# A change to a kernel

A Trainium2 kernel in raw Bass. Each change is traced through the code before it is run; then its result is given, and at the end why.

## The inputs

From the reference program:

~~~python
D_MODEL = 1024
BATCH = 1
SEQ = 256
DEPTH = 2
CTX_LEN = 256
GRID_W = 64
HEAD_DIM = 64
SSM_WIDTH = 512
SSM_GROUP = 16
SSM_GROUPS = SSM_WIDTH // SSM_GROUP
SSM_STATE = 64
DT_MIN = 0.001
DT_MAX = 0.1
GQA_HEADS = 8
GQA_KV_HEADS = 2
GQA_WIDTH = GQA_HEADS * HEAD_DIM
GQA_KV_WIDTH = GQA_KV_HEADS * HEAD_DIM
NA_HEADS = 8
NA_WIDTH = NA_HEADS * HEAD_DIM
NA_WIN_H = 8
NA_WIN_W = 16
Q_BLOCK = 128
ROPE_BASE = 10000.0
N_BRANCH = 3
IN_WIDTHS = (SSM_WIDTH, GQA_WIDTH, GQA_KV_WIDTH, GQA_KV_WIDTH, NA_WIDTH, NA_WIDTH, NA_WIDTH, N_BRANCH * D_MODEL)
IN_WIDTH = sum(IN_WIDTHS)
N_EXPERTS = 16
N_EXPERT_GROUPS = 4
EXPERTS_PER_GROUP = N_EXPERTS // N_EXPERT_GROUPS
TOP_K = 2
EXPERT_FF = 512
NORM_EPS = 1e-6
kernel_name = "hybrid_s5_gqa_natten_moe_dit"
~~~

The reference program's inputs, by name, type and shape:

~~~text
x: float32 [1, 256, 1024]
c: float32 [1, 1024]
ctx: float32 [1, 256, 1024]
c_ctx: float32 [1024]
w_mod: float32 [2, 1024, 6144]
b_mod: float32 [2, 6144]
norm1_g: float32 [2, 1024]
norm2_g: float32 [2, 1024]
w_in: float32 [2, 1024, 5888]
ssm_lam_re: float32 [2, 2, 32, 64]
ssm_lam_im: float32 [2, 2, 32, 64]
ssm_log_dt: float32 [2, 2, 32]
ssm_b_re: float32 [2, 2, 32, 64, 16]
ssm_b_im: float32 [2, 2, 32, 64, 16]
ssm_c_re: float32 [2, 2, 32, 16, 64]
ssm_c_im: float32 [2, 2, 32, 16, 64]
ssm_d: float32 [2, 512]
ssm_w_glu: float32 [2, 512, 512]
gqa_q_norm_g: float32 [2, 64]
gqa_k_norm_g: float32 [2, 64]
na_rpb: float32 [2, 8, 15, 31]
w_branch: float32 [2, 3, 512, 1024]
w_out: float32 [2, 1024, 1024]
router_w: float32 [1024, 16]
router_b: float32 [16]
moe_w_gate: float32 [2, 16, 1024, 512]
moe_w_up: float32 [2, 16, 1024, 512]
moe_w_down: float32 [2, 16, 512, 1024]
final_norm_g: float32 [1024]
~~~

## The kernel

This version passes the check below. Parts that the changes do not touch are left out, as marked.

~~~python
import math
from contextlib import ExitStack
import numpy as np
import concourse.bass as bass
from concourse import mybir
F32 = mybir.dt.float32
ALU = mybir.AluOpType
ACT = mybir.ActivationFunctionType
AX = mybir.AxisListType
P = 128
D = 1024
KD = D // P
CTX, LAT = 256, 256
NTOK = CTX + LAT
LAYERS = 2
GRID_W = 64
GRID_H = LAT // GRID_W
HD = 64
HEADS = 8
WID = 512
KW = WID // P
WIN_W = 16
RPB_ROWS, RPB_COLS = 15, 31
RPB_PAD = 2 * GRID_W - 1
NGRP, GRP, NST = 32, 16, 64
STEP = P // GRP
NCH = NTOK // STEP
# ... lines 28 to 34 stand in the diff
KF = 4
EPS = 1e-6
FAR = 1e30
# ... lines 38 to 41 left out
MOD1 = 4
# ... lines 43 to 54 left out
    at, out = 0, {}
# ... lines 56 to 60 left out
SSM, N_SSM = columns(("lre", NGRP), ("lim", NGRP), ("ldt", NGRP), ("bre", NGRP * GRP), ("bim", NGRP * GRP),
# ... lines 62 to 80 left out
def next_mod(l, q):
    return [IN_ROUND[q]] if l + 1 < LAYERS and q in IN_ROUND else []
# ... lines 83 to 89 left out
SHARED = (6, 7)
def in_loop(fill, q):
    return fill[IN_LOOP:IN_LOOP + 2] if q == 0 else fill[IN_LOOP + 1 + q:IN_LOOP + 2 + q]
# ... lines 93 to 95 left out
def slot_steps(l):
    fill = projections(l)
    mod = lambda of, n: [((of, "mr", n, half), [("mod", of, n, half)]) for half in range(2)]
    def projected(job):
        _, kind, m = (*job, 0)[:3]
# ... lines 101 to 108 left out
    for job in fill[:IN_LOOP]:
# ... lines 110 to 113 left out
        for job in in_loop(fill, q):
# ... lines 115 to 125 left out
def slot_tables(l):
    steps = slot_steps(l)
    last = {name: i for i, (_, names) in enumerate(steps) for name in names}
    at = {name: i for i, name in enumerate(dict.fromkeys(n for _, names in steps for n in names))}
    order, done, release = list(at), 0, {}
    for i, (job, names) in enumerate(steps):
        n = done
        while n < len(order) and last[order[n]] < i:
            n += 1
        release[job], done = n - done, n
        assert all(at[name] < done + RING for name in names), job
    assert done == len(order)
    return at, release
# ... lines 139 to 146 stand in the diff
    return counts
ON_SP = 2
def tile_jobs():
    names = []
    for l in range(LAYERS):
        names += [(l, "ms1"), (l, "ms1_sum")] if l == 0 else [(l, "ms1")]
        if l == 0:
            names += mod_jobs(0, range(MOD1))
        names += [(l, "u", m) for m in range(KW)]
        fill = projections(l)
        names.append(fill[0])
        for q in range(NQ + 1):
            names += [(l, "wt", q, 0), (l, "wt", q, 1)] if q < NQ else []
            names += [(l, "st", q - 1)] if q else []
# ... lines 161 to 175 stand in the diff
        for kind, *at in mix_order():
            names += [(l, "glu", *at)] if kind == "glu" else [(l, "gate", *at), (l, "br", *at)]
        names += [(l, "wo", m) for m in range(KD)]
        names += [(l, "ms2"), (l, "ms2_sum"), (l, "rt"), (l, "rt_sum")]
        names += [(l, "ht", t, n) for t in range(0 if l == 0 else CTX // P, NTOK // P) for n in range(2)]
        names += [(l, "rank")]
    names.append((LAYERS, "ms1"))
    return {n: i for i, n in enumerate(names)}
# ... lines 184 to 191 left out
    def __call__(self, ins, more=0):
# ... lines 193 to 195 left out
def spread(ap, axis, n):
    v = ap.unsqueeze(axis)
    shape = list(v.shape)
    shape[axis] = n
    return v.broadcast_to(shape)
def backbone(nc, xT, wpack, misc, ssm, dskip, rpb, const, outT):
    ctx = ExitStack()
    with ctx:
        def sb(name, shape):
            return ctx.enter_context(nc.sbuf_tensor(name, shape, F32))
        def sem(name):
            return ctx.enter_context(nc.semaphore(name))
        def sems(name, n):
            return [sem(f"{name}{i}") for i in range(n)]
        u_dram = nc.dram_tensor("u_scratch", [STEP, KW, P, NCH], F32, kind="Internal").ap()
        y_dram = nc.dram_tensor("y_scratch", [STEP, KW, P, NCH], F32, kind="Internal").ap()
# ... lines 212 to 218 left out
        qa = sb("qa", [P, KW, NTOK])
        ka = sb("ka", [P, NTOK])
# ... lines 221 to 231 left out
        qrt = sb("qrt", [P, LAT])
# ... lines 233 to 239 left out
        def cut(start, shape, parts=P):
            n = int(np.prod(shape))
            assert start + n <= ARENA, (start, shape)
            v = arena[0:parts, start:start + n]
            if len(shape) > 1:
                names = "abcd"[:len(shape)]
                v = v.rearrange(f"p ({' '.join(names)}) -> p {' '.join(names)}", **dict(zip(names, shape)))
            return v, start + n
        a0 = 0
        sm, a0 = cut(a0, [N_SSM])
        ug, a0 = cut(a0, [NGRP, NCH])
        st, a0 = cut(a0, [STEP + 1, 2, NGRP, NB])
# ... lines 252 to 258 stand in the diff
        a8s, a0 = cut(a0, [2, 2, NGRP])
        pwb, a0 = cut(a0, [2, STEP + 1, NGRP])
        a64s, a0 = cut(a0, [2, 2, NGRP])
        dsk, a0 = cut(a0, [NQ, GRP])
        up, a1 = cut(a0, [KW, STEP * NCH])
        wm, a1 = cut(a1, [2, GQ, GRP, STEP])
        wt, a1 = cut(a1, [2, GQ, P])
        wtmp, a1 = cut(a1, [GQ, GRP, STEP])
        cp, a2 = cut(a0, [2, 2 * GQ, NPOS, GRP])
        ctmp, a2 = cut(a2, [GQ, NPOS, GRP])
        zs, _ = cut(SSM["bre"].start, [(2 * STEP - 1) * GRP])
# ... lines 270 to 274 left out
        bias, a4 = cut(a3, [2, HEADS, GRID_H, GRID_W])
        probs, a5 = cut(a4, [LAG + 1, 2, NTOK])
        pt, a5 = cut(a5, [2, 2, NTOK // P, P])
        yt, a5 = cut(a5, [KW, STEP * NCH])
        mg, _ = cut(a3, [KD, NTOK])
# ... lines 280 to 316 left out
        turn_ps = ctx.enter_context(nc.psum_tensor("turn_ps", [P, 2, 512], F32))
        out_ps = ctx.enter_context(nc.psum_tensor("out_ps", [P, 2, 512], F32))
# ... lines 319 to 325 left out
        slot_in = sems("slot_in", RING)
        slot_used = sem("slot_used")
        tile_full, tile_free = sems("tile_full", BANKS), sems("tile_free", BANKS)
        turn_full, turn_free = sems("turn_full", 2), sems("turn_free", 2)
        out_full, out_free = sems("out_full", 2), sems("out_free", 2)
        dve_link, act_link, pool_link = sem("dve_link"), sem("act_link"), sem("pool_link")
        csil_zero, csil_done, mod_done = sem("csil_zero"), sem("csil_done"), sem("mod_done")
        sq_done, hx_done, h_done, h_odd = sem("sq_done"), sem("hx_done"), sem("h_done"), sem("h_odd")
# ... lines 334 to 339 stand in the diff
        pow_done, cp_done, zd_done, tm_in = sem("pow_done"), sem("cp_done"), sem("zd_done"), sem("tm_in")
        qsq_done, qnorm_done, rope_done = sem("qsq_done"), sem("qnorm_done"), sem("rope_done")
        bias_in = sem("bias_in")
# ... lines 343 to 345 left out
        twin_in, rest_in = sems("twin_in", RING), sems("rest_in", RING)
        spread_out, filled, hot_done = sem("spread_out"), sem("filled"), sem("hot_done")
        first_full, first_done = sem("first_full"), sem("first_done")
        per_block = lambda name: [sem(f"{name}_{l}") for l in range(LAYERS)]
# ... lines 350 to 357 left out
        rows_in = sems("rows_in", NTOK // P)
# ... lines 359 to 365 left out
        def c(name):
            return con[:, CON[name]]
        def s_(name):
            return sm[:, SSM[name]]
        def bank(job):
            return tile_ps[:, JOB[job] % BANKS, :]
        def wait_full(eng, job, beyond=0):
            n = JOB[job]
            eng.wait_ge(tile_full[n % BANKS], n // BANKS + 1 + beyond)
        def wait_taken(eng, job, beyond=0):
            n = JOB[job]
            eng.wait_ge(tile_free[n % BANKS], n // BANKS + 1 + beyond)
        def wait_bank(pe, job, beyond=0):
            n = JOB[job]
            if n >= BANKS:
                pe.wait_ge(tile_free[n % BANKS], n // BANKS + beyond)
        def full(job, ins):
            ins.then_inc(tile_full[JOB[job] % BANKS], 1)
        def free(job, ins):
            ins.then_inc(tile_free[JOB[job] % BANKS], 1)
# ... lines 386 to 402 left out
        mod_order = [(k[0], k[2]) for k in JOB if k[1:2] == ("mr",)]
        n_before = [0, len(pairs[0])]
        sq_before = [0, KD, 2 * KD, (2 + NTOK // P) * KD, (3 + NTOK // P) * KD]
        n_spread = [2 * NTOK // P, 2 * NTOK // P + 2 * LAT // P]
        block = ctx.enter_context(nc.Block())
        @block.sync
        def _(sp):
            sp.dma_start(con[:], const_dram).then_inc(const_in, 16)
            sp.dma_start(mis[:], misc.rearrange("l p n -> p l n")).then_inc(const_in, 16)
            sp.dma_start(x[:], xT.rearrange("(k p) n -> p k n", p=P)).then_inc(const_in, 16)
# ... lines 413 to 418 stand in the diff
                    sp.wait_ge(down_full[l - 1], before(sp, NEXP - SHELVES) * 2)
                for n in range(RING):
                    load(ring[:, n, :], slot_in[n], first + n)
                at = RING
                def next_slots(to):
                    for n in range(at, to):
                        sp.wait_ge(slot_used, base + n - RING + 1)
                        load(ring[:, n % RING, :], slot_in[n % RING], first + n)
# ... lines 427 to 437 stand in the diff
                sp.wait_ge(glu_done, (l + 1) * KW)
                for n in range(RING):
# ... lines 440 to 442 left out
                for n in range(RING):
                    held = (n_static - 1 - n) // RING * RING + n
                    sp.wait_ge(slot_used, base + held + 1)
                    load(ring[:, n, :], slot_in[n], first + n_static + n)
                wait_full(sp, (l, "wo", KD - 1))
                for n in range(N_EARLY[l], N_READY[l]):
                    load(rest_of[l][n], rest_in[n], first + n_static + 2 * RING + n)
                if N_READY[l] < RING:
                    sp.wait_ge(spread_out, 16 * n_spread[l])
                    sp.wait_ge(hrow_ready[l], 2)
                    for n in range(N_READY[l], RING):
                        load(rest_of[l][n], rest_in[n], first + n_static + 2 * RING + n)
                sp.wait_ge(route_done, l + 1)
                for e in range(SHELVES, NEXP):
                    last = before(sp, e - 1 if e == NEXP - 1 else e - SHELVES + 1)
                    for n in range(RING):
                        if n == 0:
                            sp.wait_ge(gu_full[l], last * GU_STEPS[l])
                        if n == 4:
                            sp.wait_ge(down_full[l], last * DOWN_STEPS[l])
                        load(shelf_slots(l, e)[n], shelf_in(l, e, n)[0], first + n_static + e * RING + n)
            for m in range(KD):
                sp.wait_ge(fin_done, m + 1)
                sp.dma_start(outT[m * P:(m + 1) * P, :], h[:, m, CTX:]).then_inc(stored, 16)
            sp.wait_ge(stored, 16 * KD)
        @block.tensor
        def _(pe):
            def mm(out, lhsT, rhs, start=True, stop=True):
                return nc.tensor.matmul(out, lhsT, rhs, start=start, stop=stop)
# ... lines 472 to 479 left out
            def product(job, terms, out=None, begin=True, end=True):
                if begin:
                    wait_bank(pe, job)
                out = bank(job) if out is None else out
                for k, (lhsT, rhs) in enumerate(terms):
                    ins = mm(out, lhsT, rhs, k == 0, k == len(terms) - 1)
                    if k == 0 and begin:
                        begin_job(job, ins)
                if end:
                    full(job, ins)
# ... lines 490 to 518 left out
            def modulation_columns(l, n):
                wait_taken(pe, (l, "mr", n))
# ... lines 521 to 541 left out
            def experts_on_chip(l):
# ... lines 543 to 596 left out
                for n, v in enumerate((place_diag, part_diag)):
                    pe.wait_ge(diag_done, n + 1)
                    mm(tile_ps[:, 2 + n, :], c("model_mean"), v).then_inc(spread_full, 1)
# ... lines 600 to 622 left out
            for l in range(LAYERS):
# ... lines 624 to 645 left out
                fill = projections(l)
                projection(fill[0], c0)
                for q in range(NQ + 1):
# ... lines 649 to 657 left out
                    if q:
# ... lines 659 to 664 left out
                        for g in range(GQ):
                            for r in range(2):
                                ins = mm(bank(job)[:, (r * GQ + g) * NCH:(r * GQ + g + 1) * NCH], wt[:, r, g, :],
                                         ug[:, o * GQ + g, :])
                        full(job, ins)
                    if q < NQ - 1:
                        projection(fill[1 + q], c0)
                for job in fill[NQ:IN_LOOP]:
                    projection(job, c0)
                def late_modulation(q):
                    modulation_columns(l, MOD1 + q - 1)
                    for n in next_mod(l, q):
# ... lines 677 to 682 stand in the diff
                        o = q - 1
                        fwd, bwd = out_ps[:, 0, :], out_ps[:, 1, :]
                        if l * NQ + o:
                            pe.wait_ge(y_free, l * NQ + o)
                        pe.wait_ge(tm_in, 16 * GQ * (l * NQ + o + 1))
                        pe.wait_ge(carried, l * NQ + o + 1)
                        for g in range(GQ):
                            G = o * GQ + g
                            cols = slice(g * NCH, (g + 1) * NCH)
# ... lines 692 to 718 stand in the diff
                        product((l, "qk_ms", q), [(c("head_mean"), qsq[:, t:])], bank((l, "qk_ms", q))[:, t:])
                    for n in next_mod(l, q):
                        modulation_columns(l + 1, n)
                    for job in in_loop(fill, q):
# ... lines 723 to 734 stand in the diff
                        wait_taken(pe, (l, kind, m))
                for n in range(len(us) + LAG + 1):
                    if n < len(us):
                        br, i, q0, nk = us[n]
                        qq, kk = (qa[:, i], ka[:, :]) if br == 0 else (qn[:, i], kn[:, i])
# ... lines 740 to 921 left out
        def _(act):
            A = nc.scalar.activation
            link = Link(act, act_link)
            def copy(job, out, src):
                wait_full(act, job)
                free(job, nc.scalar.copy(out, src))
# ... lines 928 to 934 left out
            def modulate(nn, which, c0):
                for k in range(KD):
                    act.wait_ge(hx_done, nn * KD + k + 1)
                    for s in range(c0 // CTX, 1 if c0 == 0 and k % 2 else 2):
                        ins = A(h[:, k, s * CTX:(s + 1) * CTX], h[:, k, s * CTX:(s + 1) * CTX], ACT.Identity,
                                scale=amuls[:, nn // 2, which, k, s:s + 1],
                                bias=mods[:, nn // 2, 3 * which, k, s:s + 1])
# ... lines 942 to 947 left out
            def copy_projection(job, c0):
# ... lines 949 to 958 left out
                elif kind == "kn":
                    copy(job, kn[:, m, :], bank(job))
                else:
                    copy(job, vn[:, m, :], bank(job))
# ... lines 963 to 965 left out
            def trigonometry(l):
                act.wait_ge(trig_in, 2 * l + 1)
                A(t8[:, 1], t8[:, 1], ACT.Exp).then_inc(trig_out, 1)
# ... lines 969 to 981 stand in the diff
                if m == 0:
                    for i in range(KW):
                        wait_taken(act, (l, "qa", i))
                    wait_taken(act, (l, "ka"))
                else:
                    wait_full(act, (l, "qk_ms", m - 1))
                A(qsq[:, t:], src, ACT.Square).then_inc(qsq_done, 1)
# ... lines 989 to 991 left out
            def experts_on_chip(l):
                def copy_rows_in(r):
                    act.wait_ge(row_full, r + 1)
                    nc.scalar.copy(hrow1, tile_ps[:, 1, 0:256]).then_inc(hrow_ready[l], 1)
# ... lines 996 to 1000 left out
                with act.Fori(0, before(act, NEXP)) as r:
# ... lines 1002 to 1004 left out
                    nc.scalar.copy(hidT1.rearrange("p f n -> p (f n)"), tile_ps[:, 2, 0:4 * BS1]).then_inc(hidT_done[l], 1)
                    copy_rows_in(r + 2)
                    act.wait_ge(down_full[l], r + 1)
                    nc.scalar.copy(ysb1, tile_ps[:, 3, 0:256]).then_inc(y_taken[l], 1)
                for k in range(KD):
                    act.wait_ge(moe_done, l * NTOK // P * KD + k + 1)
                    A(h[:, k, CTX:], x[:, k, CTX:], ACT.Square).then_inc(sq_done, 1)
# ... lines 1012 to 1015 left out
            for l in range(LAYERS):
# ... lines 1017 to 1039 left out
                act.dma_start(ug, u_dram.rearrange("j t (a g) c -> (t a) j (g c)", g=NGRP)).then_inc(ug_in, 16)
                fill = projections(l)
                copy_projection(fill[0], c0)
                for q in range(NQ + 1):
                    for r in range(2 if q < NQ else 0):
                        job = (l, "wt", q, r)
                        wait_full(act, job)
                        if q:
                            wait_full(act, (l, "st", q - 1))
                        free(job, nc.scalar.copy(wt[:, r].rearrange("p g n -> p (g n)"), bank(job)))
                    if q < NQ - 1:
                        copy_projection(fill[1 + q], c0)
                for job in fill[NQ:IN_LOOP]:
                    copy_projection(job, c0)
                head_squares(l, 0, c0)
                for q in range(NQ + 1):
# ... lines 1056 to 1063 stand in the diff
                        for g in range(GQ - ON_SP):
                            act.dma_start(tm[:, q % 2, g], lag_rows(g)).then_inc(tm_in, 16)
                    if q == NQ:
                        for n in next_mod(l, q):
                            copy_rows(l + 1, n)
                    if q < NQ:
                        for n in next_mod(l, q):
# ... lines 1071 to 1079 left out
                act.wait_ge(y_free, (l + 1) * NQ)
                act.dma_start(y_dram.rearrange("j t (a g) c -> (j t a) g c", g=NGRP), ug).then_inc(y_out, 16)
                us = pairs[l]
                for n in range(len(us) + LAG + 2):
                    if n < len(us):
                        N, nk = n_before[l] + n, us[n][3]
                        for half in range(2):
# ... lines 1087 to 1090 left out
                            free((l, "sc", n, half),
                                 A(probs[:, N % (LAG + 1), half, 0:nk], bank((l, "sc", n, half))[:, 0:nk], ACT.Exp,
                                   bias=smx[:, 0, at:at + 1], accum_out=smx[:, 1, at:at + 1]))
                    if LAG <= n < len(us) + LAG:
                        N, nk = n_before[l] + n - LAG, us[n - LAG][3]
# ... lines 1096 to 1113 stand in the diff
                for t in range(KW):
                    src = yt[:, t].rearrange("p (j c) -> p c j", j=STEP)[:, c0 // STEP:, :]
                    A(z[:, t, c0:].rearrange("p (c j) -> p c j", j=STEP), src, ACT.Gelu_apprx_tanh)\
# ... lines 1117 to 1119 left out
                for n, (kind, *at) in enumerate(order):
# ... lines 1121 to 1141 left out
                nc.scalar.copy(hrow[:, 512:D], first_bank[0][BS:P]).then_inc(first_done, 1)
                act.wait_ge(first_full, 2 * l + 2)
                act.wait_ge(turned_in[l], 1)
                nc.scalar.copy(hrow[:, 512:D], first_bank[1][BS:P]).then_inc(hrow_ready[l], 1)
                act.wait_ge(route_done, l + 1)
                act.wait_ge(filled, 32)
                with act.Fori(0, before(act, NEXP)) as r:
# ... lines 1149 to 1157 left out
                    nc.scalar.copy(ysb, y_bank).then_inc(y_taken[l], 1)
# ... lines 1159 to 1167 left out
                for n, t in enumerate(range(c0 // P, NTOK // P)):
                    act.wait_ge(rows_in[t], 32 * (l + 1 if t >= CTX // P else 1))
# ... lines 1170 to 1174 left out
        def into_steps(dve, link, l, q):
            job = (l, "st", q)
            gs = slice(q * GQ, (q + 1) * GQ)
# ... lines 1178 to 1186 left out
        def _(dve):
            link = Link(dve, dve_link)
            TT, TS, STT, CP = dve.tensor_tensor, dve.tensor_scalar, dve.scalar_tensor_tensor, dve.tensor_copy
            def angles(l):
# ... lines 1191 to 1200 left out
                TS(th, th, PI_BELOW, -PI_BELOW, ALU.min, ALU.max).then_inc(trig_in, 1)
            def discretise(l):
# ... lines 1203 to 1229 left out
                bre, bim = (s_(k).rearrange("p (g h) -> p g h", h=GRP) for k in ("bre", "bim"))
                nrb, nib = spread(nr, 2, GRP), spread(ni, 2, GRP)
                tb = wtmp.rearrange("p a b c -> p (a b c)")[:, 0:NGRP * GRP].rearrange("p (g h) -> p g h", h=GRP)
                link(TT(bb[:, 0], bre, nrb, ALU.mult))
                link(TT(tb, bim, nib, ALU.mult))
                link(TT(bb[:, 0], bb[:, 0], tb, ALU.subtract))
                link(TT(bb[:, 1], bim, nrb, ALU.mult))
                link(TT(tb, bre, nib, ALU.mult))
# ... lines 1238 to 1245 stand in the diff
                    fr, fi = spread(v[:, 0, n], 1, n), spread(v[:, 1, n], 1, n)
                    tp = sst.rearrange("p a b g n -> p (a b g n)")[:, 0:n * NGRP].rearrange("p (n g) -> p n g", n=n)
                    link(TT(v[:, 0, hi], v[:, 0, lo], fr, ALU.mult))
                    link(TT(tp, v[:, 1, lo], fi, ALU.mult))
                    link(TT(v[:, 0, hi], v[:, 0, hi], tp, ALU.subtract))
                    link(TT(v[:, 1, hi], v[:, 0, lo], fi, ALU.mult))
                    link(TT(tp, v[:, 1, lo], fr, ALU.mult))
# ... lines 1253 to 1262 stand in the diff
                            link(ins)
            def both_parts(v, re, im):
                link(CP(v[:, 0], spread(re, 1, 2)))
                link(TS(v[:, 1, 0], im, -1.0, None, ALU.mult))
                link(CP(v[:, 1, 1], im))
            def carry_powers():
                both_parts(a8s, pw[:, 0, STEP], pw[:, 1, STEP])
                link(dve.memset(pwb[:, 0, 0], 1.0))
                link(dve.memset(pwb[:, 1, 0], 0.0))
                link(CP(pwb[:, :, 1], pw[:, :, STEP]))
# ... lines 1273 to 1276 left out
                link(TT(tmp[1], now[:, ::-1], factors[1], ALU.mult))
                link(TT(nxt, nxt, tmp[0], ALU.add))
                link(TT(nxt, nxt, tmp[1], ALU.add))
# ... lines 1280 to 1293 stand in the diff
                for j in range(1, STEP):
                    step(st[:, j + 1], st[:, j], factors, [sst[:, k] for k in range(2)])
                readout_rows(l, 0)
# ... lines 1297 to 1299 left out
            def readout_part(q):
                gs = slice(q * GQ, (q + 1) * GQ)
                tmp = sst.rearrange("p a b g n -> p (a b g n)")[:, 0:GQ * NPOS * GRP]
                tmp = tmp.rearrange("p (g n h) -> p g n h", g=GQ, n=NPOS)
                pv = [spread(pws[:, r, :, gs].rearrange("p n g -> p g n"), 3, GRP) for r in range(2)]
# ... lines 1305 to 1308 left out
                TT(out, out, tmp, ALU.subtract).then_inc(cp_other, 1)
            def carry_in(q):
                gs = slice(q * GQ, (q + 1) * GQ)
# ... lines 1312 to 1337 left out
            def route(l, c0):
# ... lines 1339 to 1410 left out
                if l:
                    CP(place1, rt[:, R_ROW:R_ROW + 2, t0:, 0]).then_inc(place_step, 1)
                    TS(tab[:, 1:NEXP + 1], total, 1.0 / bs, None, ALU.mult).then_inc(route_done, 1)
                    return
                link(CP(rows[:, :, t0:], rt[:, R_ROW:R_ROW + 2, t0:, 0]))
                TS(tab[:, 1:NEXP + 1], total, 1.0 / bs, None, ALU.mult).then_inc(route_done, 1)
# ... lines 1417 to 1425 left out
            def experts_on_chip(l):
# ... lines 1427 to 1430 left out
                def join_marks(r):
                    dve.wait_ge(place_step, 2 * r + 2)
                    TT(hot1, at_slot[:, 0], at_slot[:, 1], ALU.add).then_inc(hot_done, 1)
                    TS(place1, place1, float(BS1), None, ALU.subtract).then_inc(place_step, 1)
                def turned(r):
                    dve.wait_ge(turned_in[l], r + 1)
                    CP(hsT1.rearrange("p a n -> p (a n)"), tile_ps[:, 1, 256:512]).then_inc(hsT_done[l], 1)
                CP(slot1, c("slot")).then_inc(share_step, 1)
# ... lines 1439 to 1448 left out
                with dve.Fori(0, before(dve, NEXP)) as r:
# ... lines 1450 to 1458 left out
                    TS(slot1, slot1, float(BS1), None, ALU.add).then_inc(share_step, 1)
# ... lines 1460 to 1463 left out
                for k in range(KD):
                    xt = x[:, k, CTX:]
# ... lines 1466 to 1471 stand in the diff
                wait_full(dve, job)
                free(job, TT(v, bank(job)[:, 0:8].rearrange("p (t s) -> p t s", s=2),
                             spread(mis[:, l, MISC["bmod"]][:, 4 * n:4 * n + 4], 2, 2), ALU.add))
                for last, which, since in ((MOD1 - 1, 0, 0), (NMOD - 1, 1, MOD1)):
                    if n == last:
                        for i in range(since, n + 1):
                            wait_taken(dve, (l, "mc", i))
                        gain = spread(mis[:, l, MISC[("n1", "n2")[which]]], 2, 2)
# ... lines 1480 to 1482 left out
            for l in range(LAYERS):
# ... lines 1484 to 1498 left out
                def copy_input(m):
                    job = (l, "u", m)
                    wait_full(dve, job)
                    free(job, CP(up[:, m].rearrange("p (j c) -> p j c", j=STEP)[:, ::-1],
                                 bank(job).rearrange("p (c j) -> p j c", j=STEP)))
                for m in range(KW - 1):
                    copy_input(m)
                for q in range(NQ):
# ... lines 1507 to 1513 stand in the diff
                    link(TT(wm[:, 0], wm[:, 0], wtmp, ALU.subtract))
                    link(TT(wm[:, 1], pv[0], bv[1], ALU.mult))
                    link(TT(wtmp, pv[1], bv[0], ALU.mult))
# ... lines 1517 to 1528 left out
                wait_taken(dve, (l, "st", NQ - 1))
                scan_blocks(l)
                for q in range(NQ + 1):
                    if q in SHARED:
                        dve.wait_ge(cp_other, l * len(SHARED) + SHARED.index(q) + 1)
# ... lines 1534 to 1539 left out
                    if q:
                        o = q - 1
                        v = ug[:, o * GQ:(o + 1) * GQ].rearrange("p g c -> p (g c)")
                        dve.wait_ge(y_full, l * NQ + o + 1)
                        link(CP(v, out_ps[:, 1, 0:GQ * NCH]))
                        TT(v, v, out_ps[:, 0, 0:GQ * NCH], ALU.add).then_inc(y_free, 1)
                    if 0 < q < NQ:
                        modulation_block(l, MOD1 + q - 1)
                    for n in next_mod(l, q):
                        modulation_block(l + 1, n)
# ... lines 1550 to 1555 stand in the diff
                        n = l * (KW + 1) + q + 1
# ... lines 1557 to 1570 stand in the diff
                        br, i, q0, nk = us[n]
                        N = n_before[l] + n
                        for half in range(2):
                            job = (l, "sc", n, half)
                            wait_full(dve, job)
                            if br == 1 and q0 >= CTX:
                                v = bank(job)[:, CTX:NTOK]
                                b = bias[:, (q0 - CTX) // P, 2 * i + half].rearrange("p r c -> p (r c)")
# ... lines 1579 to 1593 left out
                    if 0 <= part < 2:
                        dve.wait_ge(bias_in, 16 * GRID_H * (l + 1))
# ... lines 1596 to 1600 left out
                for n, (kind, *at) in enumerate(mix_order()):
# ... lines 1602 to 1609 left out
                    wait_taken(dve, (l, "gate", hf, b, m))
# ... lines 1611 to 1642 left out
                def copy_rows_in(r):
                    dve.wait_ge(turned_in[l], r + 1)
                    CP(hsT.rearrange("p k n -> p (k n)"), rows_bank).then_inc(hsT_done[l], 1)
                dve.wait_ge(first_full, 2 * l + 1)
                CP(hrow[:, 0:512], first_bank[0][0:BS]).then_inc(first_done, 1)
                copy_rows_in(0)
                dve.wait_ge(first_full, 2 * l + 2)
                CP(hrow[:, 0:512], first_bank[1][0:BS]).then_inc(hrow_ready[l], 1)
# ... lines 1651 to 1656 left out
                def add_rows(n):
# ... lines 1658 to 1660 left out
                    for k in range(KD):
                        xt = x[:, k, t * P:(t + 1) * P]
                        STT(xt, (turn_ps, out_ps)[n % 2][:, k // 4, k % 4 * P:(k % 4 + 1) * P],
                            mod[:, 5, k, t * P // CTX:t * P // CTX + 1], xt, ALU.mult, ALU.add).then_inc(moe_done, 1)
# ... lines 1665 to 1678 left out
        def _(pool):
# ... lines 1680 to 1691 left out
            for l in range(LAYERS):
                modulate_odd(2 * l, 0)
                pool.wait_ge(pow_done, l + 1)
                wait_full(pool, (l, "st", NQ - 1))
                wait_full(pool, (l, "wt", NQ - 1, 1))
                cre, cim = (s_(k).rearrange("p (g h) -> p g h", h=GRP) for k in ("cre", "cim"))
                for q in range(NQ):
                    gs = slice(q * GQ, (q + 1) * GQ)
                    if q >= 2:
                        pool.wait_ge(y_full, l * NQ + q - 1)
                    pv = [spread(pws[:, r, :, gs].rearrange("p n g -> p g n"), 3, GRP) for r in range(2)]
# ... lines 1703 to 1706 left out
                    if q in SHARED:
                        TT(o0, o0, ctmp, ALU.add).then_inc(cp_done, 1)
                    else:
# ... lines 1710 to 1712 left out
                        TT(o1, o1, ctmp, ALU.subtract).then_inc(cp_done, 1)
                    pool.wait_ge(cp_done, l * NQ + q + 1)
# ... lines 1715 to 1752 left out
                with pool.Fori(2, n_blocks + 1) as r:
                    pool.wait_ge(turned_in[l], r)
                    pool.dma_start(hrow, sorted_in[bass.ds(r * BS, BS)]).then_inc(hrow_in[l], 16)
# ... lines 1756 to 1764 left out
def constants(c, c_ctx, router_w, router_b, final_norm_g):
# ... lines 1766 to 1770 left out
    rot = np.zeros((P, P), np.float32)
# ... lines 1772 to 1840 left out
def kernel(x, c, ctx, c_ctx, w_mod, b_mod, norm1_g, norm2_g, w_in,
# ... lines 1842 to 1865 left out
    rpb = np.zeros((LAYERS, HEADS, RPB_ROWS, RPB_PAD), f32)
# ... lines 1867 to 1880 left out
~~~

## The check

Each version is built for the chip and then run in the instruction-level simulator with its race detector on. The run must end, and the outputs must be finite and agree with the reference within bounds. A version can fail by a data race, a semaphore race, a deadlock, NaN or inf, wrong values, a read of memory that it has not written, or a refusal by the build. The simulator fills memory that was never written with NaN and refuses most reads of bytes that still belong to an earlier tile.

## Change 1, to the kernel above

~~~diff
--- before.py
+++ after.py
@@ -28,7 +28,7 @@
 NCC = CTX // STEP
 GQ = 4
 NQ = NGRP // GQ
-NPOS = STEP + 2
+NPOS = STEP + 1
 NB = NCH // STEP
 NEXP, EGRP = 16, 4
 EXP_GROUPS = NEXP // EGRP
@@ -139,8 +139,8 @@
 def used_before_round(l):
     fill, counts, done, q = projections(l), [], 0, 0
     for job, _ in slot_steps(l):
-        while q < NQ and (job[1:] in [("mr", n, 0) for n in [MOD1 + q]] or
-                          job in in_loop(fill, q) or (job[0] == l + 1 and job[2] in next_mod(l, q))):
+        while q <= NQ and (job[1:] in [("mr", n, 0) for n in [MOD1 + q]] or job[1] == "gate" or
+                           job in in_loop(fill, q) or (job[0] == l + 1 and job[2] in next_mod(l, q))):
             counts.append(done)
             q += 1
         done += RELEASE[l].get(job, 0)
@@ -161,15 +161,14 @@
             names += fill[1 + q:2 + q] if q < NQ - 1 else []
         names += fill[NQ:IN_LOOP]
         for q in range(NQ + 1):
-            names += [(l, "z", q, 0), (l, "z", q, 1)] if q < NQ else []
             late = [(l, "mc", MOD1 + q - 1)] if q else []
             late += [(l + 1, "mr", n) for n in next_mod(l, q)]
             names += late
+            names += [(l, "rope", q - 1)] if 0 < q <= KW + 1 else []
             names += [(l, "qk_ms", q)] if q <= KW else []
             names += [(l + 1, "mc", n) for n in next_mod(l, q)]
             names += in_loop(fill, q)
             names += [(l, "mr", MOD1 + q)] if q < NQ else []
-            names += [(l, "rope", q)] if q <= KW else []
         n_pairs = len(attention_pairs(l))
         for u in range(n_pairs + LAG + 1):
             names += [(l, "sc", u, 0), (l, "sc", u, 1)] if u < n_pairs else []
@@ -252,7 +251,7 @@
         bb, a0 = cut(a0, [2, NGRP, GRP])
         pw, a0 = cut(a0, [2, STEP + 1, NGRP])
         into = st[:, STEP]
-        pww, a0 = cut(a0, [2, STEP, NGRP])
+        pww, a0 = cut(a0, [2, NGRP, STEP])
         pws, a0 = cut(a0, [2, NPOS, NGRP])
         t8, a0 = cut(a0, [12, NGRP])
         sst, a0 = cut(a0, [2, 2, NGRP, NB])
@@ -334,6 +333,7 @@
         ssm_in = sem("ssm_in")
         u_out, ug_in, y_out, y_in = sem("u_out"), sem("ug_in"), sem("y_out"), sem("y_in")
         wm_done, carried = sem("wm_done"), sem("carried")
+        z_full, z_free = sems("z_full", 2), sems("z_free", 2)
         y_full, y_free = sem("y_full"), sem("y_free")
         trig_in, trig_out = sem("trig_in"), sem("trig_out")
         cp_other = sem("cp_other")
@@ -413,6 +413,13 @@
             def load(dst, arrived, n):
                 src = wpack[n].rearrange("p (k n) -> p k n", k=dst.shape[1]) if len(dst.shape) == 3 else wpack[n] if isinstance(n, int) else wpack[bass.ds(n, 1)].rearrange("a p n -> (a p) n")
                 sp.dma_start(dst, src).then_inc(arrived, 16)
+            def load_bias(l, r):
+                line = (l * GRID_H + r) * HEADS * GRID_H
+                sp.dma_start(
+                    bias[(r % 2) * GRID_W:(r % 2 + 1) * GRID_W, r // 2].rearrange("p h r c -> p (h r) c"),
+                    bass.AP(tensor=rpb.tensor, offset=line * GRID_W * RPB_PAD + GRID_W - 1,
+                            ap=[[RPB_PAD - 1, GRID_W], [GRID_W * RPB_PAD, HEADS * GRID_H], [1, GRID_W]]))\
+                    .then_inc(bias_in, 16)
             for l in range(LAYERS):
                 first, n_static, base = FIRST[l], N_STATIC[l], USED[l]
                 if l:
@@ -427,11 +434,20 @@
                     return to
                 for q, used in enumerate(used_before_round(l)):
                     at = next_slots(min(used + RING, n_static))
+                    if q == NQ:
+                        break
                     sp.wait_ge(zd_done, 2 * (l * NQ + q + 1))
                     if q >= 2:
                         sp.wait_ge(y_full, l * NQ + q - 1)
                     for g in range(GQ - ON_SP, GQ):
                         sp.dma_start(tm[:, q % 2, g], lag_rows(g)).then_inc(tm_in, 16)
+                sp.wait_ge(y_free, (l + 1) * NQ)
+                for r in range(GRID_H):
+                    load_bias(l, r)
+                sp.wait_ge(y_out, 16 * (l + 1))
+                for t in range(KW):
+                    sp.dma_start(yt[:, t].rearrange("p (j c) -> p j c", j=STEP),
+                                 y_dram[:, t].rearrange("j p c -> p j c")).then_inc(y_in, 16)
                 next_slots(n_static)
                 for o in range(2):
                     sp.wait_ge(out_free[o], (l + 1) * KW)
@@ -677,6 +693,21 @@
                         modulation(l + 1, n, l)
                 lower, upper = slice(0, NST), slice(NST, P)
                 for q in range(NQ + 1):
+                    if q < NQ:
+                        pe.wait_ge(cp_done, l * NQ + q + 1)
+                        if q in SHARED:
+                            pe.wait_ge(cp_other, l * len(SHARED) + SHARED.index(q) + 1)
+                        if l * NQ + q:
+                            for n in range(2):
+                                pe.wait_ge(z_free[n], l * NQ + q)
+                        for r in range(2):
+                            for g in range(GQ):
+                                at_q = (q % 2) * GQ + g
+                                for n, (d, lags) in enumerate(((lower, slice(0, STEP)), (upper, slice(1, NPOS)))):
+                                    ins = mm(turn_ps[:, n][32 * g:32 * g + GRP, 0:P], bb[d, r, q * GQ + g, :],
+                                             cp[d, r, at_q, lags].rearrange("p a b -> p (a b)"), r == 0, r == 1)
+                                    if (g, r) == (GQ - 1, 1):
+                                        ins.then_inc(z_full[n], 1)
                     if q == NQ:
                         late_modulation(q)
                     if q:
@@ -692,27 +723,19 @@
                             for d, to in ((lower, fwd), (upper, bwd)):
                                 mm(to[:, cols], tm[d, o % 2, g, :], ug[d, G, :], True, False)
                             for r in range(2):
-                                co = cp[:, r, (o % 2) * GQ + g, 1:STEP + 1].rearrange("p a b -> p (a b)")
-                                mm(fwd[:, cols], co[lower], st[lower, 0:STEP, r, G].rearrange("p j b -> p b j"), False, r == 1)
-                                s = st[upper, 0:STEP, r, G].rearrange("p j (a b) -> p a b j", a=2)[:, :, ::-1, ::-1]
-                                b = mm(bwd[:, cols], co[upper], s, False, r == 1)
-                        b.then_inc(y_full, 1)
-                    if q < NQ:
-                        pe.wait_ge(cp_done, l * NQ + q + 1)
-                        if q in SHARED:
-                            pe.wait_ge(cp_other, l * len(SHARED) + SHARED.index(q) + 1)
-                        for n in range(2):
-                            wait_bank(pe, (l, "z", q, n))
-                        for r in range(2):
-                            for g in range(GQ):
-                                at_q = (q % 2) * GQ + g
-                                for n, (d, lags) in enumerate(((lower, slice(0, STEP)), (upper, slice(2, NPOS)))):
-                                    ins = mm(bank((l, "z", q, n))[32 * g:32 * g + GRP, 0:P], bb[d, r, q * GQ + g, :],
-                                             cp[d, r, at_q, lags].rearrange("p a b -> p (a b)"), r == 0, r == 1)
-                                    if (g, r) == (GQ - 1, 1):
-                                        full((l, "z", q, n), ins)
+                                at_o = (o % 2) * GQ + g
+                                co = [cp[d, r, at_o, lags].rearrange("p a b -> p (a b)")
+                                      for d, lags in ((lower, slice(1, NPOS)), (upper, slice(0, STEP)))]
+                                mm(fwd[:, cols], co[0], st[lower, 0:STEP, r, G].rearrange("p j b -> p b j"), False, r == 1)
+                                back = st[upper, 0:STEP, r, G].rearrange("p j (a b) -> p a b j", a=2)[:, :, ::-1, ::-1]
+                                ins = mm(bwd[:, cols], co[1], back, False, r == 1)
+                        ins.then_inc(y_full, 1)
                     if 0 < q < NQ:
                         late_modulation(q)
+                    if 0 < q <= KW + 1:
+                        pe.wait_ge(qnorm_done, l * (KW + 1) + q)
+                        v = qa[:, q - 1, CTX:] if q - 1 < KW else ka[:, CTX:]
+                        product((l, "rope", q - 1), [(c("rot"), v)], bank((l, "rope", q - 1))[:, 0:LAT])
                     if q <= KW:
                         t = c0 if q < KW else 0
                         pe.wait_ge(qsq_done, l * (KW + 1) + q + 1)
@@ -723,12 +746,9 @@
                         projection(job, c0)
                     if q < NQ:
                         modulation(l, MOD1 + q, l)
-                    if q <= KW:
-                        pe.wait_ge(qnorm_done, l * (KW + 1) + q + 1)
-                        v = qa[:, q, CTX:] if q < KW else ka[:, CTX:]
-                        product((l, "rope", q), [(c("rot"), v)], bank((l, "rope", q))[:, 0:LAT])
                 us = pairs[l]
-                pe.wait_ge(y_free, (l + 1) * NQ)
+                for taken in (y_free, *z_free):
+                    pe.wait_ge(taken, (l + 1) * NQ)
                 pe.wait_ge(rope_done, (l + 1) * (KW + 1))
                 for m in range(KW):
                     for kind in ("qn", "kn", "vn"):
@@ -969,13 +989,6 @@
                 act.wait_ge(trig_in, 2 * l + 2)
                 A(t8[:, 4], t8[:, 2], ACT.Sin).then_inc(trig_out, 1)
                 A(t8[:, 5], t8[:, 2], ACT.Sin, scale=0.5).then_inc(trig_out, 1)
-            def load_bias(l, r):
-                line = (l * GRID_H + r) * HEADS * GRID_H
-                act.dma_start(
-                    bias[(r % 2) * GRID_W:(r % 2 + 1) * GRID_W, r // 2].rearrange("p h r c -> p (h r) c"),
-                    bass.AP(tensor=rpb.tensor, offset=line * GRID_W * RPB_PAD + GRID_W - 1,
-                            ap=[[RPB_PAD - 1, GRID_W], [GRID_W * RPB_PAD, HEADS * GRID_H], [1, GRID_W]]))\
-                    .then_inc(bias_in, 16)
             def head_squares(l, m, c0):
                 t = c0 if m < KW else 0
                 src = qa[:, m, t:] if m < KW else ka[:, t:]
@@ -1056,8 +1069,8 @@
                     if q < NQ:
                         if q:
                             act.wait_ge(tm_in, 16 * GQ * (l * NQ + q))
-                        job = (l, "z", q, 0)
-                        copy(job, zs[:, (STEP - 1) * GRP:], bank(job)[:, 0:P])
+                        act.wait_ge(z_full[0], l * NQ + q + 1)
+                        nc.scalar.copy(zs[:, (STEP - 1) * GRP:], turn_ps[:, 0, 0:P]).then_inc(z_free[0], 1)
                         act.wait_ge(zd_done, 2 * (l * NQ + q + 1))
                         if q >= 2:
                             act.wait_ge(y_full, l * NQ + q - 1)
@@ -1096,18 +1109,11 @@
                         act.wait_ge(turn_full[1], N + 1)
                         nc.scalar.copy(pt[:, N % 2, 1, 0:nk // P].rearrange("p t n -> p (t n)"), turn_ps[:, 1, 0:nk])\
                             .then_inc(turn_free[1], 1)
-                    line = n // 2 if l == 0 and n % 2 == 0 else n if l else None
-                    if line in range(GRID_H):
-                        load_bias(l, line)
-                    if line in range(GRID_H, GRID_H + KW):
-                        t = line - GRID_H
-                        act.wait_ge(y_out, 16 * (l + 1))
-                        act.dma_start(yt[:, t].rearrange("p (j c) -> p j c", j=STEP),
-                                      y_dram[:, t].rearrange("j p c -> p j c")).then_inc(y_in, 16)
                     B = n - LAG - 2
                     if B >= 0 and us[B][2] == NTOK - P:
                         br, i = us[B][0:2]
                         O = (l * 2 + br) * KW + i
+                        act.wait_ge(y_out, 16 * (l + 1))
                         act.wait_ge(out_full[O % 2], 2 * (O // 2 + 1))
                         nc.scalar.copy(bo[1 + br][:, i, c0:], out_ps[:, O % 2, c0:]).then_inc(out_free[O % 2], 1)
                 act.wait_ge(y_in, 16 * KW * (l + 1))
@@ -1238,8 +1244,8 @@
                 link(TT(bb[:, 1], bb[:, 1], tb, ALU.add))
                 powers(pw)
                 F, B = slice(0, NST), slice(NST, P)
-                link(CP(pww[F], pw[F, :, 0:STEP]))
-                link(CP(pww[B], pw[B, :, 0:STEP][:, :, ::-1]))
+                link(CP(pww[F], pw[F, :, 0:STEP].rearrange("p r j g -> p r g j")))
+                link(CP(pww[B], pw[B, :, 0:STEP][:, :, ::-1].rearrange("p r j g -> p r g j")))
             def powers(v):
                 for n in (1, 2, 4):
                     lo, hi = slice(1, n + 1), slice(n + 1, 2 * n + 1)
@@ -1253,10 +1259,10 @@
                     link(TT(v[:, 1, hi], v[:, 1, hi], tp, ALU.add))
             def readout_powers(l):
                 F, B = slice(0, NST), slice(NST, P)
-                for d, at in ((F, slice(0, STEP + 1)), (B, slice(1, NPOS))):
+                for d in (F, B):
                     for r, sign in ((0, 1.0), (1, -1.0)):
                         src = pw[d, r] if d is F else pw[d, r][:, ::-1]
-                        ins = TS(pws[d, r, at], src, sign, None, ALU.mult)
+                        ins = TS(pws[d, r], src, sign, None, ALU.mult)
                         if (d, r) == (B, 1):
                             ins.then_inc(pow_done, 1)
                         else:
@@ -1280,14 +1286,14 @@
             def readout_rows(l, q):
                 if q:
                     dve.wait_ge(tm_in, 16 * GQ * (l * NQ + q))
-                job = (l, "z", q, 1)
-                back = bank(job)[:, 0:P]
+                back = turn_ps[:, 1, 0:P]
                 mid = slice((STEP - 1) * GRP, STEP * GRP)
-                wait_full(dve, job)
+                n = l * NQ + q + 1
+                dve.wait_ge(z_full[1], n)
                 CP(zs[:, 0:(STEP - 1) * GRP], back[:, 0:(STEP - 1) * GRP]).then_inc(zd_done, 1)
-                wait_taken(dve, (l, "z", q, 0))
-                free(job, TT(zs[:, mid], zs[:, mid], back[:, mid], ALU.add))
-                wait_taken(dve, job)
+                dve.wait_ge(z_free[0], n)
+                TT(zs[:, mid], zs[:, mid], back[:, mid], ALU.add).then_inc(z_free[1], 1)
+                dve.wait_ge(z_free[1], n)
                 TT(zs[:, mid], zs[:, mid], dsk[:, q, :], ALU.add).then_inc(zd_done, 1)
             def scan_blocks(l):
                 factors = [spread(a8s[:, k], 3, NB) for k in range(2)]
@@ -1466,6 +1472,15 @@
                     STT(xt, sum_bank[k // 2][:, k % 2 * 256:(k % 2 + 1) * 256], mods[:, l, 5, k, 1:2], xt, ALU.mult, ALU.add)\
                         .then_inc(moe_done, 1)
                 dve.wait_ge(moe_done, l * NTOK // P * KD + KD)
+            def rotated(l, m):
+                v = qa[:, m, CTX:] if m < KW else ka[:, CTX:]
+                dve.wait_ge(qnorm_done, l * (KW + 1) + m + 1)
+                job = (l, "rope", m)
+                wait_full(dve, job)
+                free(job, TT(qrt[:], bank(job)[:, 0:LAT], c("sin"), ALU.mult))
+                link(TT(v, v, c("cos"), ALU.mult))
+                wait_taken(dve, job)
+                TT(v, v, qrt[:], ALU.add).then_inc(rope_done, 1)
             def modulation_block(l, n):
                 job = (l, "mc", n)
                 v = mods[:, l].rearrange("p a k s -> p (a k) s")[:, 4 * n:4 * n + 4]
@@ -1507,7 +1522,7 @@
                     gs = slice(q * GQ, (q + 1) * GQ)
                     if q:
                         wait_full(dve, (l, "wt", q - 1, 1))
-                    pv = [spread(pww[:, r, :, gs].rearrange("p j g -> p g j"), 2, GRP) for r in range(2)]
+                    pv = [spread(pww[:, r, gs], 2, GRP) for r in range(2)]
                     bv = [spread(bb[:, r, gs, :], 3, STEP) for r in range(2)]
                     link(TT(wm[:, 0], pv[0], bv[0], ALU.mult))
                     link(TT(wtmp, pv[1], bv[1], ALU.mult))
@@ -1550,6 +1565,8 @@
                     if q + 1 in SHARED:
                         dve.wait_ge(y_full, l * NQ + q)
                         readout_part(q + 1)
+                    if 0 < q <= KW + 1:
+                        rotated(l, q - 1)
                     t = c0 if q < KW else 0
                     v, g = (qa[:, q], qg8[:, 0:1]) if q < KW else (ka[:, :], ms("kg"))
                     if q <= KW:
@@ -1557,14 +1574,6 @@
                         wait_taken(dve, (l, "qk_ms", q))
                         link(dve.reciprocal(qrs[:, t:], qrs[:, t:]))
                         STT(v[:, t:], v[:, t:], g, qrs[:, t:], ALU.mult, ALU.mult).then_inc(qnorm_done, 1)
-                    if q <= KW:
-                        dve.wait_ge(qnorm_done, n)
-                        job = (l, "rope", q)
-                        wait_full(dve, job)
-                        free(job, TT(qrt[:], bank(job)[:, 0:LAT], c("sin"), ALU.mult))
-                        link(TT(v[:, CTX:], v[:, CTX:], c("cos"), ALU.mult))
-                        wait_taken(dve, job)
-                        TT(v[:, CTX:], v[:, CTX:], qrt[:], ALU.add).then_inc(rope_done, 1)
                 us = pairs[l]
                 for n in range(len(us) + LAG + 1):
                     if n < len(us):
~~~

### Trace

1. Hunks in order.
- NPOS goes from 10 to 9 (`cp`, `ctmp`, `pws`).
- `used_before_round` gains an entry and a test for `gate`.
- The `z` jobs leave the tile list, and `rope` moves one round later.
- `pww` becomes [2, NGRP, STEP].
- New semaphores `z_full[2]` and `z_free[2]`.
- The bias and `yt` loads move from ACT to SP.
- PE does z before y, into `turn_ps`, with new lag slices. PE rope is delayed, and PE waits on `z_free` before attention.
- ACT copies z from `turn_ps` and gains a `y_out` wait.
- DVE: `pww`, `readout_powers`, `readout_rows`, `rotated`.

2. Are the lag indices still right?
- Old backward table: `pws[B, 1+i] = pw[8-i]`. z took slots 2..9, powers 7..0; y took slots 1..8, powers 8..1.
- New: `pws[B, i] = pw[8-i]`. z upper takes `slice(1, NPOS)`, powers 7..0; y upper takes `slice(0, STEP)`, powers 8..1.
- Forward z takes slots 0..7, and forward y takes slots 1..8, powers 1..8, as before.
- `pws[d, r]` is [64, 9, 32], the shape of `pw[d, r]`. Indices agree.

3. Is `pww` consistent? The copies permute `r j g` to `r g j`, giving [64, 2, 32, 8] on both sides. The reader `spread(pww[:, r, gs], 2, GRP)` has shape [128, 4, 16, 8], as the old one did after its rearrange. The size stays 512 elements.

4. Arena overlap. `cp` has 2·8·9·16 = 2304 elements and `ctmp` 576, ending 2880 past `a0` where the old end was 3200. `up` ends at 2048, `wm` at 3072 and `wt` at 4096. Of these three, the new pair overlaps only `up` and `wm`. The Pool engine waits for the last `st` and `wt` jobs before writing. Space shrinks in `pws`, `cp` and `ctmp`. The DVE scratch uses 4·9·16 = 576 of 2048 elements in `sst`. Closed.

5. Do the fixed banks in `experts_on_chip` (`tile_ps[:, 2 + n, :]`) shift? Two z jobs times NQ = 8 is 16 removed per layer. The printed indices 1..3 suggest four banks, and 16 is a multiple of four, so the residues stay. Rope keeps its count of five.

6. Does the rope order deadlock?
- PE in round q: late `mc`, next-layer `mr`, `rope q-1`, `qk_ms q`, next-layer `mc`, projections, `mr`. The new name list has this order.
- At q = 1, rope 0 waits `qnorm_done >= 5l+1`, which DVE posts at the end of its round 0. At q = 5 it waits for 5l+5, from round 4. Round 8 has none.
- DVE takes next-layer `mc` before `rotated`. PE reaches that `mc` after rope, with at most `qk_ms` between them in the name list; with four banks it does not reuse rope's bank, so it does not wait for `rotated`. No cycle.

7. z handshake.
- PE at l=0, q=0 waits for nothing on `z_free`; at q=1 both must be 1; at l=1, q=0 both 8; at l=1, q=7 both 15.
- ACT waits `z_full[0] >= 8l+q+1` and increments `z_free[0]`. DVE waits `z_full[1]` at the same value, and increments `z_free[1]` after its last PSUM read.
- Can z(q) before y(q-1) stall? `cp_done` for q = 6 needs y(4), done in PE round 5. DVE's `readout_part(6)` in its round 5 waits `y_full >= 8l+5`, also posted in PE round 5. Progress holds.
- ACT touches bank 0 of `turn_ps` and DVE bank 1, so the engines do not collide. The start flags fall in separate quadrants for each g, and the Trainium skill's PSUM page makes zero regions per bank × quadrant.

8. `turn_ps` against its other users. Attention starts on PE after `y_free` and both `z_free` reach 8(l+1). At l=1 the z writes come after layer 0's `add_rows` reads, which produce the `x` that layer 1's norm and projections need. Ordered by data.

9. SP loads.
- `sp.wait_ge(y_free, (l + 1) * NQ)` places the bias writes after every y product and its evacuation; those products consumed `tm`, `cp` and `st`.
- `y_in` loads follow `y_out >= 16(l+1)`. ACT's `bo` copy gains a `y_out` wait of its own.
- Can SP starve PE? The ninth count loads up to used + RING before `y_free` is awaited. The assertion in `slot_tables` covers every slot used by the next job, and y(7) needs no slot. Remaining loads need only earlier releases. SP reaches `y_out` while ACT proceeds from `y_free`. No cycle.

10. Who writes each byte the new z reads touch? PE writes `turn_ps[:, n][32 * g:32 * g + GRP, 0:P]`, that is partitions 0–15, 32–47, 64–79 and 96–111. ACT reads `turn_ps[:, 0, 0:P]`, all 128 partitions and 128 columns. DVE reads `back = turn_ps[:, 1, 0:P]`, also on all partitions, in the copy of columns 0:112 and in the add on columns 112:128.

11. Who wrote partitions 16–31, 48–63, 80–95 and 112–127 before l=0, q=0? Under the old names they lay in `tile_ps` banks, which the `u`, `wt` and projection jobs had already filled over 128 partitions. In `turn_ps` the printed writers are the z products; the attention turns and the expert rows, whose readers are printed, use it too. Attention of layer 0 follows all z rounds, and the expert rows come later still. A matmul moves only its output partitions; the skill's PSUM page says that on inactive partitions of a written quadrant the bit is set and the data untouched. No change adds a memset. Some early PE and set-up lines are left out, so a prior full write there cannot be excluded, but none is printed.

12. Does it matter if only valid rows are consumed later? `lag_rows` is left out; the products were placed at 16 rows per quadrant, so the idle rows may never reach `tm`. The ACT copy and DVE operations still read 64 never-written partitions at the first trip and put NaN into `zs`. The DVE add then operates on those values.

13. Weighing: indices, handshakes, bank residues and SP order hold. The riskiest new access is the 128-partition read of `turn_ps` at l=0, q=0, with half its partitions lacking any printed writer. That happens on every schedule. The forecast is a failure for reading never-written PSUM, with NaN in `zs` as the next form. Doubt remains from the omitted set-up lines and from the idle rows possibly staying unused.

Verdict before the run: it reads memory that it has not written, or goes out of bounds (chance of passing: 42 in 100).

### Result

The version read memory that it had not written, or went out of bounds.

~~~text
RuntimeError: Attempt to read data for psum tensor turn_ps (id: 2) accessed memory that's partially uninitialized
~~~

## Why change 1 failed

Another version passed the same check. Against the failing version:

~~~diff
--- before.py
+++ after.py
@@ -248,6 +248,7 @@
         sm, a0 = cut(a0, [N_SSM])
         ug, a0 = cut(a0, [NGRP, NCH])
         st, a0 = cut(a0, [STEP + 1, 2, NGRP, NB])
+        bb_on, _ = cut(a0, [(2 * NGRP + 1) * GRP])
         bb, a0 = cut(a0, [2, NGRP, GRP])
         pw, a0 = cut(a0, [2, STEP + 1, NGRP])
         into = st[:, STEP]
@@ -702,9 +703,9 @@
                                 pe.wait_ge(z_free[n], l * NQ + q)
                         for r in range(2):
                             for g in range(GQ):
-                                at_q = (q % 2) * GQ + g
+                                at_q, at_g = (q % 2) * GQ + g, (r * NGRP + q * GQ + g) * GRP
                                 for n, (d, lags) in enumerate(((lower, slice(0, STEP)), (upper, slice(1, NPOS)))):
-                                    ins = mm(turn_ps[:, n][32 * g:32 * g + GRP, 0:P], bb[d, r, q * GQ + g, :],
+                                    ins = mm(turn_ps[32 * g:32 * g + 32, n, 0:P], bb_on[d, at_g:at_g + 32],
                                              cp[d, r, at_q, lags].rearrange("p a b -> p (a b)"), r == 0, r == 1)
                                     if (g, r) == (GQ - 1, 1):
                                         ins.then_inc(z_full[n], 1)
~~~

The changed z products write `turn_ps[:, n][32 * g:32 * g + GRP, 0:P]`: for g = 0..3 that is partitions 0–15, 32–47, 64–79 and 96–111. The readers take all 128 partitions: `nc.scalar.copy(zs[:, (STEP - 1) * GRP:], turn_ps[:, 0, 0:P])` on ACT, and `back = turn_ps[:, 1, 0:P]` on DVE. At l=0, q=0 no printed line has written the other 64 partitions of `turn_ps`; the attention turns and expert rows come later. Either reader can be the one refused; the message names only the tensor.

In the earlier kernel the same 16-row products went into `tile_ps` banks of the `z` jobs. Likely earlier full-height jobs such as `u` and `wt` in those banks had filled the idle rows.

The repair widens the output to `32 * g:32 * g + 32` and the stationary operand to 32 columns, `bb_on[d, at_g:at_g + 32]`. All 128 partitions are then written before any read, which cures the read; the 16 extra rows hold products of the 16 arena elements that follow: the next group's `bb`, or the start of `pw` for the last group at r=1.

The PSUM page says a matmul leaves inactive partitions' data untouched, so a chip would copy leftovers into idle rows of `zs`. Whether those rows reach `tm` depends on `lag_rows`, left out, so harm on a chip is unclear (not run). The rule on unwritten reads is the simulator's, from the message.

The trace in hindsight. Steps 10 and 11 decided it: 16 of every 32 partitions written, 128 read, no earlier printed writer. Two smaller statements are false. Step 12: the reads "put NaN into `zs`"; the simulator refused the read, so nothing was stored. Step 4: "576 of 2048 elements in `sst`"; `sst` holds 2·2·32·8 = 1024 elements, and the 576 still fit. The result settles step 11's doubt about a hidden full write. Step 5 inferred four banks, step 8 leaned on data order through left-out lines, and step 9's slot argument rested partly on unprinted ones.

To carry over. When matmul outputs that fill part of each quadrant move to another PSUM tensor, compare the partitions written with those the readers take, and find who first filled the remainder under the new name.
